# A change to a kernel

A Trainium2 kernel in raw Bass. Each change is traced through the code before it is run; then its result is given, and at the end why.

## The inputs

From the reference program:

~~~python
D_MODEL = 1024
BATCH = 1
SEQ = 256
DEPTH = 1
N_HEADS = 16
N_KV_GROUPS = 4
HEADS_PER_GROUP = N_HEADS // N_KV_GROUPS
D_QK = 96
D_V = 64
CMP_BLOCK = 32
CMP_STRIDE = 16
CMP_HIDDEN = 256
SLC_BLOCK = 64
SLC_TOPN = 16
SLC_QUERY_BLOCK = 64
WINDOW = 512
WIN_QUERY_BLOCK = 128
ATTN_SCALE = D_QK ** -0.5
FORCE_BONUS = 1e6
N_BUCKETS = 32
MAX_DISTANCE = 128
CONV_CHANNELS = D_MODEL
CONV_WIDTH = 31
PEER_HEADS = 8
PEER_NKEYS = 128
PEER_EXPERTS = PEER_NKEYS * PEER_NKEYS
PEER_DQ = 256
PEER_TOPK = 16
PEER_TOKEN_BLOCK = 128
Q_COLS = N_HEADS * D_QK
K_COLS = N_KV_GROUPS * D_QK
V_COLS = N_KV_GROUPS * D_V
NSA_GATE_COLS = 3 * N_HEADS
GLU_COLS = 2 * CONV_CHANNELS
MERGE_COLS = 2 * D_MODEL
IN_SPLITS = (Q_COLS, K_COLS, K_COLS, K_COLS, V_COLS, V_COLS, V_COLS, NSA_GATE_COLS, GLU_COLS, MERGE_COLS)
IN_COLS = sum(IN_SPLITS)
NORM_EPS = 1e-6
NEG_INF = -1e30
kernel_name = 'hybrid_nsa_conformer_peer_block'
~~~

The reference program's inputs, by name, type and shape:

~~~text
x: float32 [1, 256, 1024]
c: float32 [1, 1024]
w_ada: float32 [1, 1024, 6144]
b_ada: float32 [1, 6144]
g_pre_mix: float32 [1, 1024]
g_post_mix: float32 [1, 1024]
g_pre_ffn: float32 [1, 1024]
g_post_ffn: float32 [1, 1024]
rel_table: float32 [32, 16]
w_in: float32 [1, 1024, 7600]
cmp_w1k: float32 [1, 3072, 256]
cmp_w2k: float32 [1, 256, 96]
cmp_pos_k: float32 [1, 32, 96]
cmp_w1v: float32 [1, 2048, 256]
cmp_w2v: float32 [1, 256, 64]
cmp_pos_v: float32 [1, 32, 64]
w_attn_out: float32 [1, 1024, 1024]
conv_w: float32 [1, 31, 1, 1024]
conv_b: float32 [1, 1024]
conv_ln_g: float32 [1, 1024]
conv_ln_b: float32 [1, 1024]
w_conv_out: float32 [1, 1024, 1024]
w_out: float32 [1, 1024, 1024]
peer_wq: float32 [1, 1024, 2048]
peer_subkeys: float32 [1, 8, 2, 128, 128]
peer_u: float32 [1, 16384, 1024]
peer_v: float32 [1, 16384, 1024]
~~~

## The kernel

This version passes the check below. Parts that the changes do not touch are left out, as marked.

~~~python
from contextlib import ExitStack
import numpy as np
import concourse.bass as bass
from concourse import mybir
F32 = mybir.dt.float32
F32R = mybir.dt.float32r
I32 = mybir.dt.int32
U32 = mybir.dt.uint32
ALU = mybir.AluOpType
ACT = mybir.ActivationFunctionType
AX = mybir.AxisListType.X
P = 128
D = 1024
DT = D // P
SEQ = 256
TT = SEQ // P
HEADS = 16
GROUPS = 4
REP = HEADS // GROUPS
DQK = 96
DV = 64
CMP_L = 32
CMP_ST = 16
NCMP = SEQ // CMP_ST - 1
NBLK = SEQ // CMP_ST
NCG = GROUPS * NBLK - 1
HID = 256
SCALE = DQK ** -0.5
BUCKETS = 32
MAXDIST = 128
TAPS = 31
PADT = TAPS - 1
PH = 8
NK = 128
TOPK = 16
NE = PH * TOPK
REV = 2 * SEQ - 1
EPS = 1e-6
NEG = -1e30
RING = 4
SPLITS = 2
ROUND = 8
CH = 8
CPT = NE // CH
SEG = 4
UNITS = TT * CPT // SEG
T_GLU, T_MERGE, T_GROUP, T_V, T_CO, T_AO, T_OUT, T_WQ, TILES = 0, 16, 32, 64, 72, 80, 88, 96, 112
T_PLAIN = T_WQ + 4
C_BADA, C_GPM, C_GOM, C_GPF, C_GOF, C_CB, C_LG, C_LB, C_CW = 0, 48, 56, 64, 72, 80, 88, 96, 104
NCOLS = C_CW + TAPS * DT
VHALF = (2 * GROUPS * DV + 3 * HEADS) // 2
class Chain:
    def __init__(self, eng, sem):
        self.eng, self.sem, self.n, self.k = eng, sem, 0, 0
    def add(self, ins):
        ins.then_inc(self.sem, 1)
        self.k += 1
        return self.n + self.k
    def link(self, ins):
        self.eng.wait_ge(self.sem, self.add(ins))
    def enter(self, i, per):
        self.base, self.per = self.n + self.k, per
        self.n, self.k = self.base + i * per, 0
    def leave(self, times):
        assert self.k == self.per, self.k
        self.n, self.k = self.base + self.per * times, 0
def build(nc, a, out):
    ctx = ExitStack()
    with ctx:
        def sb(name, shape, dt=F32):
            return ctx.enter_context(nc.sbuf_tensor(name, shape, dt))
        def sem(name):
            return ctx.enter_context(nc.semaphore(name))
        arena = sb("arena", [P, 16, D])
        ring = arena[:, 0:RING, :]
# ... lines 76 to 81 left out
        w1 = arena[:, 8:16, :].rearrange("p a b -> p (a b)").rearrange("p (l n) -> p l n", n=HID)
        urow = arena[:, 8:16, :]
        def vrow(s):
            return arena[:, (s + 4) % CH, :]
# ... lines 86 to 94 left out
        V = sb("V", [P, TT, 2 * GROUPS * DV])
# ... lines 96 to 98 left out
        yf = y[:, :, :].rearrange("p a b -> p (a b)")
        swork = yf[:, 0:512].rearrange("p (m k) -> p m k", k=NK)
        cand = yf[:, 512:1024].rearrange("p (h c) -> p h c", h=2)
        cwork = yf[:, 1024:1536].rearrange("p (h c) -> p h c", h=2)
        oneh = yf[:, 1536:2048].rearrange("p (e c) -> p e c", c=TOPK)
        sig = sb("sig", [P, 2 * DT, SEQ])
        h2 = sig[:, 0:8, :].rearrange("p a b -> p (a b)").rearrange("p (t d) -> p t d", t=TT)
        tb = arena[:, 8:12, :].rearrange("p a b -> p (a b)").rearrange("p (h t) -> p h t", h=HEADS)
        qf = qT[:, :, :].rearrange("p a b -> p (a b)")
        ohc = qf[0:BUCKETS + 1, 0:NCMP * SEQ].rearrange("p (n t) -> p n t", n=NCMP)
        rows = [qf[:, v * D:(v + 1) * D] for v in range(3)] + [V[:, :, :].rearrange("p a b -> p (a b)")]
        query = qT[:, 0:4, :]
        h2T = qT[:, 4:12, :]
        sc = sb("sc", [P, 4096])
        xs = sc[:, 0:2048].rearrange("p (t d) -> p t d", t=TT)
        ohr = sc[0:BUCKETS + 1, 2048:2560]
        cact = sc[:, 3072:4096]
        kcA, kcB, vcAB = (sc[:, 1024 * i:1024 * i + 1024] for i in range(3))
        attn = xs
        ssb = sc[:, :].rearrange("p (t m k) -> p t m k", t=TT, k=NK)
        S_ = sb("S", [P, 2 * 2 * SEQ])
        S = S_[:, :].rearrange("p (u b t) -> p u b t", u=2, b=2)
        revsb = S_[0:HEADS, 0:512]
        wide = S_[:, :].rearrange("p (j t) -> p j t", j=DT)
        junk = sc[:, 0:1024]
        PT = sb("PT", [P, 2, 512])
# ... lines 125 to 127 left out
        cols = sb("cols", [P, NCOLS])
# ... lines 129 to 132 left out
        table = sb("table", [BUCKETS + 1, HEADS])
# ... lines 134 to 141 left out
        tbc = sb("tbc", [P, TT, HEADS, NCMP])
# ... lines 143 to 145 left out
        Z = sb("Z", [P, 2, REP, 3])
# ... lines 147 to 158 left out
        EU = SEG * CH
# ... lines 160 to 176 left out
        pb = ctx.enter_context(nc.psum_tensor("pb", [P, 8, 512], F32))
        s_x, s_c, s_cols, s_tbl, s_oh, s_small = (sem(n) for n in
                                                  ("x_in", "c_in", "cols_in", "table_in", "onehot_in", "small_in"))
        ring_in = [sem(f"ring_in{i}") for i in range(RING)]
        ada_in1 = [sem(f"ada_in1_{i}") for i in range(8)]
        ada_in = [sem(f"ada_in{i}") for i in range(8)]
        ada_more = [sem(f"ada_more{i}") for i in range(8)]
        rev_out, tb_in, w1_in, sub_in = sem("rev_out"), sem("tb_in"), sem("w1_in"), sem("sub_in")
        ring_used, ada_used = sem("ring_used"), sem("ada_used")
        w_hi, w_lo, x_hi, x_lo = sem("w_hi"), sem("w_lo"), sem("x_hi"), sem("x_lo")
        g_const, g_rowok, g_chain = sem("g_const"), sem("g_rowok"), sem("g_chain")
        a_c, a_ss, a_std, a_rev, a_cmpb = (sem(n) for n in ("a_c", "a_ss", "a_std", "a_rev", "a_cmpb"))
        a_evac, a_v, a_gk, a_hk, a_kc, a_gv, a_hv, a_vc, a_stdc, a_z = (
            sem(n) for n in ("a_evac", "a_v", "a_gk", "a_hk", "a_kc", "a_gv", "a_hv", "a_vc", "a_stdc", "a_z"))
        p_tk, p_tv = sem("p_tk"), sem("p_tv")
        a_cexp, a_exp, a_pt, a_pct, a_at, a_row, a_h2T, a_q, a_wexp = (
            sem(n) for n in ("a_cexp", "a_exp", "a_pt", "a_pct", "a_at", "a_row", "a_h2T", "a_q", "a_wexp"))
        a_s = sem("a_s")
        a_turn, a_gl, a_dg = sem("a_turn"), sem("a_gl"), sem("a_dg")
        p_rev, p_cmpb, p_xT, p_mean, p_var, p_hk, p_kc, p_hv, p_vc = (
            sem(n) for n in ("p_rev", "p_cmpb", "p_xT", "p_mean", "p_var", "p_hk", "p_kc",
                             "p_hv", "p_vc"))
        p_cs, p_s, p_t, p_ct, p_o, p_at, p_ao, p_row, p_out, p_h2T, p_q, p_sc = (
            sem(n) for n in ("p_cs", "p_s", "p_t", "p_ct", "p_o", "p_at", "p_ao", "p_row", "p_out", "p_h2T",
                             "p_q", "p_sc"))
        v_chain, v_xs, v_hT, v_y, v_vec, v_pos, v_yc, v_sq, v_yn, v_zb = (
            sem(n) for n in ("v_chain", "v_xs", "v_hT", "v_y", "v_vec", "v_pos", "v_yc", "v_sq", "v_yn", "v_zb"))
        v_cs, v_csub, v_st, v_mx, v_coef, v_o, v_at, v_m, v_row, v_x2, v_h2 = (
            sem(n) for n in ("v_cs", "v_csub", "v_st", "v_mx", "v_coef", "v_o", "v_at", "v_m", "v_row", "v_x2",
                             "v_h2"))
# ... lines 207 to 211 left out
        rev_dram = nc.dram_tensor("rev_scratch", (HEADS, P, REV), F32).ap()
        def unit_keys(n):
            tt, h = divmod(n, HEADS)
            return tt, h, h // REP, h % REP, P * (tt + 1)
        NU = TT * HEADS
        block = ctx.enter_context(nc.Block())
        @block.sync
        def _(sp):
            sp.dma_start(cact, a["c"].partition_broadcast(P)).then_inc(s_c, 16)
            for s in range(8):
                sp.dma_start(adaw0[:, s, :], a["w_ada"][s]).then_inc(ada_in[s], 16)
            sp.dma_start(cols[:, :], a["cols"]).then_inc(s_cols, 16)
            sp.dma_start(x[:, :, :], a["x"].rearrange("(t p) d -> p t d", p=P)).then_inc(s_x, 16)
            for s in range(8):
                sp.dma_start(adaw[:, s, :], a["w_ada"][8 + s]).then_inc(ada_in1[s], 16)
            sp.dma_start(table[0:BUCKETS, :], a["rel_table"]).then_inc(s_tbl, 16)
            for s in range(RING):
                sp.wait_ge(ada_used, s + 1)
                sp.dma_start(ring[:, s, :], a["w_stream"][s]).then_inc(ring_in[s], 16)
            sp.dma_start(ohr, a["onehot_rev"]).then_inc(s_oh, 16)
            sp.dma_start(ohc, a["onehot_cmp"]).then_inc(s_oh, 16)
            sp.dma_start(posk[:, :], a["pos_k"]).then_inc(s_small, 16)
            sp.dma_start(posv[:, :], a["pos_v"]).then_inc(s_small, 16)
            sp.dma_start(w2k[:, :, :], a["w2k"]).then_inc(s_small, 16)
            sp.dma_start(w2v[:, :, :], a["w2v"]).then_inc(s_small, 16)
            with sp.Fori(1, T_PLAIN // RING + 1) as r:
                for s in range(RING):
                    sp.wait_ge(w_lo, (r - 1) * RING + s + 1)
                    sp.dma_start(ring[:, s, :], a["w_stream"][r * RING + s]).then_inc(ring_in[s], 16)
            with sp.Fori(T_PLAIN // RING + 1, TILES // RING) as r:
                for s in range(RING):
                    sp.wait_ge(ring_used, (r - 1) * RING + s + 1)
                    sp.dma_start(ring[:, s, :], a["w_stream"][r * RING + s]).then_inc(ring_in[s], 16)
            for t in range(TT):
                sp.wait_ge(v_out, t + 1)
                sp.dma_start(out[t * P:(t + 1) * P, :], x[:, t, :]).then_inc(o_done, 16)
            sp.wait_ge(o_done, 16 * TT)
        @block.gpsimd
        def _(g):
            g_ch = Chain(g, g_chain)
            g_ch.link(nc.gpsimd.memset(table[BUCKETS:BUCKETS + 1, :], NEG))
            nc.gpsimd.memset(eps[:, :], EPS).then_inc(g_const, 1)
            nc.gpsimd.memset(ones[:, :], 1.0 / D).then_inc(g_const, 1)
            g_ch.link(nc.gpsimd.memset(ident[:, :], 0.0))
            nc.gpsimd.affine_select(out=ident[:, :], in_=ident[:, :], compare_op=ALU.not_equal, fill=1.0, base=0,
                                    pattern=[[-1, P]], channel_multiplier=1).then_inc(g_const, 1)
            nc.gpsimd.iota(iota16[:, :], pattern=[[1, TOPK]], base=0, channel_multiplier=0,
                           allow_small_or_imprecise_dtypes=True).then_inc(g_const, 1)
            g_ch.link(nc.gpsimd.memset(rowok[:, :], 1.0))
            nc.gpsimd.affine_select(out=rowok[:, :], in_=rowok[:, :], compare_op=ALU.is_ge, fill=0.0,
                                    base=-(CMP_L - 1), pattern=[[0, 1]], channel_multiplier=1).then_inc(g_rowok, 1)
            def split_lo(slot, tile):
                g.wait_ge(w_hi, tile + 1)
                g.sem_inc(g_turn, 1)
                nc.gpsimd.tensor_tensor(wlo[:, slot % SPLITS, :], ring[:, slot % RING, :],
                                        whi[:, slot % SPLITS, :].bitcast(F32), ALU.subtract).then_inc(w_lo, 1)
            def split_rounds(first, last):
                with g.Fori(first, last) as r:
                    for s in range(ROUND):
                        split_lo(s, r * ROUND + s)
            split_rounds(0, T_MERGE // ROUND + 1)
            g.wait_ge(a_rev, 1)
            g.dma_start(rev_dram, revsb[:, 0:REV].unsqueeze(1).broadcast_to((HEADS, P, REV))).then_inc(rev_out, 16)
            split_rounds(T_MERGE // ROUND + 1, T_V // ROUND)
            g.wait_ge(ada_used, 48)
            g.dma_start(w1[:, :, :], a["w1k"]).then_inc(w1_in, 16)
            split_rounds(T_V // ROUND, T_CO // ROUND)
            for s in range(SPLITS):
                split_lo(s, T_CO + s)
            g.wait_ge(p_hk, 1)
            g.dma_start(w1[:, 0:CMP_ST, :], a["w1v"]).then_inc(w1_in, 16)
            g.wait_ge(rev_out, 16)
            g.wait_ge(p_hv, 1)
            g.dma_start(tb, bass.AP(rev_dram.tensor, P - 1, [[REV - 1, P], [P * REV, HEADS], [1, SEQ]])
                        ).then_inc(tb_in, 16)
            for s in range(SPLITS, ROUND):
                split_lo(s, T_CO + s)
            for s in range(SPLITS):
                split_lo(s, T_AO + s)
            g.wait_ge(p_s, NU)
            g.dma_start(subk, a["subkeys"]).then_inc(sub_in, 16)
# ... lines 293 to 299 left out
            with g.Fori(0, UNITS) as k:
                g.wait_ge(v_idx, k + 1)
                g.sem_inc(g_turn, 1)
                for b in range(SEG):
                    c = k * SEG + b
                    nc.gpsimd.tensor_copy(stage[:, b, :], idx[:, c, :]).then_inc(g_staged, 1)
                    g.wait_ge(g_staged, c + 1)
                    g.sem_inc(g_turn, 1)
# ... lines 308 to 322 left out
        def _(pe):
# ... lines 324 to 327 left out
            for j in range(DT):
# ... lines 329 to 331 left out
                if j % 2:
                    last.then_inc(p_xT, 1)
            def column_tile(bank, slot, tile):
                w = slot % SPLITS
                pe.wait_ge(w_hi, tile + 1)
                for k in range(DT):
                    mm(pb[:, bank, 0:SEQ], whi[:, w, k * P:(k + 1) * P], xhi[:, k, :], start=(k == 0), stop=False)
                for k in range(DT):
                    mm(pb[:, bank, 0:SEQ], whi[:, w, k * P:(k + 1) * P], xlo[:, k, :], start=False, stop=False)
                pe.wait_ge(w_lo, tile + 1)
                for k in range(DT):
                    last = mm(pb[:, bank, 0:SEQ], wlo[:, w, k * P:(k + 1) * P], xhi[:, k, :],
                              start=False, stop=(k == DT - 1))
                last.then_inc(ring_used, 1)
            def column_round(r, first=False):
                for s in range(ROUND):
                    if not first or s >= 4:
                        pe.wait_ge(a_evac, r * ROUND + (s - 3))
                    column_tile(s % 4, s, r * ROUND + s)
            pe.wait_ge(x_lo, DT)
            column_round(0, first=True)
            column_round(1)
            pe.wait_ge(s_tbl, 16)
            pe.wait_ge(s_oh, 32)
            mm(pb[0:HEADS, 4, :], table[:, :], ohr, start=True, stop=True).then_inc(p_rev, 1)
            for t in range(TT):
                for n in range(NCMP):
                    o = (t * NCMP + n) * HEADS
                    last = mm(pb[:, 5, o:o + HEADS], ohc[:, n, t * P:(t + 1) * P], table[:, :], start=True, stop=True)
            last.then_inc(p_cmpb, 1)
            with pe.Fori(T_MERGE // ROUND, T_V // ROUND) as r:
                column_round(r)
            pe.wait_ge(a_evac, T_V)
            for k in range(DT):
                w = k % SPLITS
                pe.wait_ge(w_lo, T_V + k + 1)
                for t in range(TT):
                    for hf in range(2):
                        cols_ = slice(hf * VHALF, (hf + 1) * VHALF)
                        for xp, wp in ((xhi, whi), (xlo, whi), (xhi, wlo)):
                            last = mm(pb[:, 2 * t + hf, 0:VHALF], xp[:, k, t * P:(t + 1) * P], wp[:, w, cols_],
                                      start=(k == 0 and xp is xhi and wp is whi), stop=(k == DT - 1 and wp is wlo))
                last.then_inc(ring_used, 1)
            pe.wait_ge(v_y, 2)
            for k in range(DT):
                last = mm(pb[:, 4, 0:SEQ], ones[:, :], y[:, k, :], start=(k == 0), stop=(k == DT - 1))
            last.then_inc(p_mean, 1)
            pe.wait_ge(w1_in, 16)
            pe.wait_ge(v_pos, 4)
            for l in range(CMP_L):
                src = kcA if l < CMP_ST else kcB
                last = mm(pb[0:NCG, 5, 0:HID], src[:, l:l + (NCG - 1) * CMP_ST + 1:CMP_ST], w1[:, l, :],
                          start=(l == 0), stop=(l == CMP_L - 1))
            last.then_inc(p_hk, 1)
            pe.wait_ge(v_sq, 1)
            for k in range(DT):
                last = mm(pb[:, 4, SEQ:2 * SEQ], ones[:, :], upad[:, k, 0:SEQ], start=(k == 0), stop=(k == DT - 1))
            last.then_inc(p_var, 1)
            def hidden_transposed(u, bank):
                for hh in range(2):
                    last = nc.tensor.transpose(pb[:, bank, hh * 64:hh * 64 + NCG], htok[:, u, hh * P:(hh + 1) * P],
                                               ident[0:NCG, 0:NCG])
                return last
            pe.wait_ge(a_gk, 1)
            hidden_transposed(0, 6).then_inc(p_tk, 1)
            pe.wait_ge(w1_in, 32)
            for l in range(CMP_ST):
                last = mm(pb[0:NCG, 7, 0:HID], vcAB[:, l:l + (NCG - 1) * CMP_ST + 1:CMP_ST], w1[:, l, :],
                          start=(l == 0), stop=(l == CMP_ST - 1))
            last.then_inc(p_hv, 1)
            pe.wait_ge(a_hk, 1)
            pe.wait_ge(s_small, 64)
            for k in range(2):
                last = mm(pb[0:DQK, 6, 256:256 + NCG], w2k[:, k, :], hidk[:, k, 0:NCG], start=(k == 0), stop=(k == 1))
            last.then_inc(p_kc, 1)
            pe.wait_ge(x_lo, 2 * DT)
            pe.wait_ge(a_v, 6)
# ... lines 409 to 412 left out
            pe.wait_ge(a_gv, 1)
            hidden_transposed(1, 5).then_inc(p_tv, 1)
            pe.wait_ge(a_hv, 1)
            for g in range(GROUPS):
                for k in range(2):
                    last = mm(pb[0:NCMP, 5, 256 + g * DV:256 + (g + 1) * DV], hidv[:, k, g * NBLK:g * NBLK + NCMP],
                              w2v[:, k, :], start=(k == 0), stop=(k == 1))
            last.then_inc(p_vc, 1)
            pe.wait_ge(a_kc, 1)
            pe.wait_ge(a_vc, 1)
            pe.wait_ge(v_zb, DT)
            pe.wait_ge(a_stdc, 1)
            def cmp_scores(gi):
                tt, g = divmod(gi, GROUPS)
                if gi >= 1:
                    pe.wait_ge(v_cs, gi)
                for hh in range(REP):
                    last = mm(pb[:, 4, hh * NCMP:(hh + 1) * NCMP], qT[0:DQK, g * REP + hh, tt * P:(tt + 1) * P],
                              kcT[:, g * NBLK:g * NBLK + NCMP], start=True, stop=True)
                last.then_inc(p_cs, 1)
            def cmp_transposes(gi):
                pe.wait_ge(a_cexp, gi + 1)
                if gi >= 1:
                    pe.wait_ge(a_pct, gi)
                for hh in range(REP):
                    last = nc.tensor.transpose(pb[0:NCMP, 5, hh * P:(hh + 1) * P], Sc[:, hh, :], ident[:, :])
                last.then_inc(p_ct, 1)
            def scores(n):
                tt, h, g, hh, keys = unit_keys(n)
                if n >= 2:
                    pe.wait_ge(v_st, n - 1)
                mm(pb[:, n % 2, 0:2 * keys], qT[:, h, tt * P:(tt + 1) * P], kT[:, g, 1:3, 0:keys],
                   start=True, stop=True).then_inc(p_s, 1)
            def transposes(n):
                tt, h, g, hh, keys = unit_keys(n)
                pe.wait_ge(a_exp, 2 * (n + 1))
                if n >= 2:
                    pe.wait_ge(a_pt, n - 1)
                for b in range(2):
                    for kb in range(tt + 1):
                        o = (b * (tt + 1) + kb) * P
                        last = nc.tensor.transpose(pb[:, 2 + n % 2, o:o + P], S[:, n % 2, b, kb * P:(kb + 1) * P],
                                                   ident[:, :])
                last.then_inc(p_t, 1)
# ... lines 457 to 501 left out
            def row(v):
                pe.wait_ge(v_row, v + 1)
                if v >= 2:
                    pe.wait_ge(a_row, v - 1)
                for j in range(DT):
                    last = mm(pb[:, 2 + 2 * (v % 2) + j // 4, (j % 4) * P:(j % 4 + 1) * P], wide[:, j, :], ident[:, :],
                              start=True, stop=True)
                last.then_inc(p_row, 1)
# ... lines 510 to 534 left out
            for m in range(2 * PH + 1):
                if m < 2 * PH:
# ... lines 537 to 540 left out
                    else:
                        pe.wait_ge(ring_in[m % RING], 16 * ((T_WQ + m) // RING + 1))
                        if T_WQ + m == T_PLAIN:
                            pe.wait_ge(a_h2T, 4)
# ... lines 545 to 557 left out
            pe.sem_inc(v_free, CH // 2)
            def expert_chunk(t, b, c, first=False):
                for s in range(CH):
                    pe.wait_ge(v_in[s], c * 16 + 16)
                    pe.wait_ge(a_dg, c * CH + (s + 1))
                    for hf in range(2):
                        last = mm(pb[:, 4 + 2 * t + hf, :], diag[:, b, s, :], vrow(s)[:, hf * 512:(hf + 1) * 512],
                                  start=(first and s == 0), stop=False, skip_group_check=True)
                    last.then_inc(v_free, 1)
# ... lines 567 to 573 left out
        def _(act):
            fn = nc.scalar.activation
            def turn():
                act.sem_inc(a_turn, 1)
            act.wait_ge(s_c, 16)
            fn(cact, cact, ACT.Silu).then_inc(a_c, 1)
            act.wait_ge(s_x, 16)
            for t in range(TT):
                fn(xs[:, t, :], x[:, t, :], ACT.Square, accum_out=ss[:, t:t + 1]).then_inc(a_ss, 1)
            act.wait_ge(a_ss, TT)
            act.wait_ge(g_const, 4)
            fn(std[:, 0:TT], ss[:, 0:TT], ACT.Sqrt, scale=1.0 / D, bias=eps[:, :]).then_inc(a_std, 1)
            def evac(tile, s, dst, func):
                act.wait_ge(ring_used, tile + (s + 1))
                turn()
                fn(dst, pb[:, s % 4, 0:SEQ], func).then_inc(a_evac, 1)
            def split_hi(slot, tile):
                act.wait_ge(ring_in[slot % RING], tile_landed(slot, tile))
                if not isinstance(tile, int) or tile >= SPLITS:
                    act.wait_ge(ring_used, tile + (1 - SPLITS))
                turn()
                fn(whi[:, slot % SPLITS, :], ring[:, slot % RING, :], ACT.Copy).then_inc(w_hi, 1)
            def tile_landed(slot, tile):
                return (tile - slot % RING) * (16 // RING) + 16
            split_hi(0, 0)
            split_hi(1, 1)
            for j in range(DT):
                act.wait_ge(v_hT, j + 1)
                fn(xhi[:, j, :], y[:, j, :], ACT.Copy).then_inc(x_hi, 1)
            def ada_load(i):
                for s in range(8):
                    act.wait_ge(ada_used, (i - 1) * 8 + s + 1)
                    act.dma_start(adaw[:, s, :], a["w_ada"][i * 8 + s]).then_inc(ada_more[s], 16)
            ada_load(2)
            with act.Fori(0, T_MERGE // ROUND) as r:
                for s in range(ROUND):
                    split_hi(s + SPLITS, r * ROUND + (s + SPLITS))
                    if s % 2 == 0:
                        evac(r * ROUND, s, upad[:, r * 4 + s // 2, PADT:PADT + SEQ], ACT.Copy)
                    else:
                        evac(r * ROUND, s, y[:, r * 4 + s // 2, :], ACT.Sigmoid)
            ada_load(3)
            act.wait_ge(p_rev, 1)
            fn(revsb, pb[0:HEADS, 4, :], ACT.Copy).then_inc(a_rev, 1)
            act.wait_ge(p_cmpb, 1)
            for t in range(TT):
                o = t * NCMP * HEADS
                last = fn(tbc[:, t, :, :],
                          pb[:, 5, o:o + NCMP * HEADS].rearrange("p (n h) -> p h n", n=NCMP), ACT.Copy)
            last.then_inc(a_cmpb, 1)
            with act.Fori(0, (T_GROUP - T_MERGE) // ROUND) as r:
                for s in range(ROUND):
                    split_hi(s + SPLITS, r * ROUND + (s + SPLITS + T_MERGE))
                    evac(r * ROUND + T_MERGE, s, sig[:, r * ROUND + s, :], ACT.Sigmoid)
            for g0, g1 in ((0, 1), (1, 3), (3, GROUPS)):
                with act.Fori(g0, g1) as g:
                    for s in range(ROUND):
                        split_hi(s + SPLITS, g * ROUND + (s + SPLITS + T_GROUP))
                        if s < REP:
# ... lines 633 to 642 left out
            for t in range(TT):
                fn(V[:, t, 0:VHALF], pb[:, 2 * t, 0:VHALF], ACT.Copy).then_inc(a_v, 1)
                fn(V[:, t, VHALF:512], pb[:, 2 * t + 1, 0:512 - VHALF], ACT.Copy).then_inc(a_v, 1)
            for t in range(TT):
                fn(gates[:, t, :, :], pb[:, 2 * t + 1, 512 - VHALF:VHALF], ACT.Sigmoid).then_inc(a_v, 1)
            act.wait_ge(p_hk, 1)
            fn(htok[:, 0, :], pb[0:NCG, 5, 0:HID], ACT.Gelu_apprx_tanh).then_inc(a_gk, 1)
            act.wait_ge(p_var, 1)
            fn(stdc[:, :], pb[:, 4, SEQ:2 * SEQ], ACT.Sqrt, bias=eps[:, :]).then_inc(a_stdc, 1)
            act.wait_ge(p_tk, 1)
            fn(hidk[:, :, 0:NCG], pb[:, 6, 0:P].rearrange("p (a b) -> p a b", a=2)[:, :, 0:NCG],
               ACT.Copy).then_inc(a_hk, 1)
            act.wait_ge(v_yn, 1)
            for j in range(DT):
                fn(y[:, j, :], y[:, j, :], ACT.Silu, scale=cols[:, C_LG + j:C_LG + j + 1],
                   bias=cols[:, C_LB + j:C_LB + j + 1]).then_inc(a_z, 1)
            for j in range(DT):
                act.wait_ge(a_z, j + 1)
                fn(xhi[:, j, :], y[:, j, :], ACT.Copy).then_inc(x_hi, 1)
            act.wait_ge(p_kc, 1)
            fn(kcT[:, :], pb[0:DQK, 6, 256:256 + NCG], ACT.Copy).then_inc(a_kc, 1)
            act.wait_ge(p_hv, 1)
            fn(htok[:, 1, :], pb[0:NCG, 7, 0:HID], ACT.Gelu_apprx_tanh).then_inc(a_gv, 1)
            for s in range(ROUND):
                split_hi(s + SPLITS, T_CO + s + SPLITS)
            act.wait_ge(p_tv, 1)
            fn(hidv[:, :, 0:NCG], pb[:, 5, 0:P].rearrange("p (a b) -> p a b", a=2)[:, :, 0:NCG],
               ACT.Copy).then_inc(a_hv, 1)
            act.wait_ge(p_vc, 1)
            fn(vcv[:, :], pb[0:NCMP, 5, 256:256 + GROUPS * DV], ACT.Copy).then_inc(a_vc, 1)
            def exps(n):
                tt, h, g, hh, keys = unit_keys(n)
                gi = n // REP
                act.wait_ge(v_mx, n + 1)
                if gi >= 2 and hh == 0:
                    act.wait_ge(v_coef, gi - 1)
                for b in range(2):
                    fn(S[:, n % 2, b, 0:keys], S[:, n % 2, b, 0:keys], ACT.Exp, bias=nm[:, n % 2, b:b + 1],
                       accum_out=Z[:, gi % 2, hh, 1 + b:2 + b]).then_inc(a_exp, 1)
            for n in range(NU + 1):
# ... lines 683 to 688 left out
                if n >= 1:
# ... lines 690 to 694 left out
                    fn(PT[:, u % 2, 0:2 * P * (tt + 1)], pb[:, 2 + u % 2, 0:2 * P * (tt + 1)],
                       ACT.Copy).then_inc(a_pt, 1)
                if n < NU and n % REP == 1:
                    act.wait_ge(p_ct, gi + 1)
                    if gi >= 1:
                        act.wait_ge(p_o, gi * REP)
                    fn(PcT[0:NCMP, :], pb[0:NCMP, 5, :], ACT.Copy).then_inc(a_pct, 1)
            for t in range(TT):
                for jj in range(2):
                    act.wait_ge(p_at, 2 * t + jj + 1)
                    fn(xhi[:, 4 * jj:4 * jj + 4, t * P:(t + 1) * P],
                       pb[:, 2 + 2 * t + jj, :].rearrange("p (j t) -> p j t", j=4), ACT.Copy).then_inc(x_hi, 1)
            for s in range(ROUND):
                split_hi(s + SPLITS, T_AO + s + SPLITS)
# ... lines 709 to 712 left out
            def row(v):
                act.wait_ge(p_row, v + 1)
                fn(rows[v], pb[:, 2 + 2 * (v % 2):4 + 2 * (v % 2), :].rearrange("p a b -> p (a b)"),
                   ACT.Copy).then_inc(a_row, 1)
# ... lines 717 to 752 left out
            def unit_exp(k):
                act.wait_ge(v_wsub, k + 1)
                fn(wgt[:, SEG * k:SEG * (k + 1), :], wgt[:, SEG * k:SEG * (k + 1), :], ACT.Exp).then_inc(a_wexp, 1)
# ... lines 756 to 774 left out
        def _(dve):
            V_ = nc.vector
            ch = Chain(dve, v_chain)
            dve.sem_inc(u_free, CH)
            def ada_part(i, landed, n, w=adaw):
                for s in range(8):
                    dve.wait_ge(landed[s], n * 16 + 16)
                    V_.tensor_tensor_reduce(out=w[:, s, :], in0=w[:, s, :], in1=cact, scale=1.0, scalar=0.0,
                                            op0=ALU.mult, op1=ALU.add, accum_out=modst[:, s:s + 1]
                                            ).then_inc(ada_used, 1)
                dve.wait_ge(ada_used, i * 8 + 8)
                ch.link(V_.tensor_tensor(mod[:, bass.ds(i * 8, 8)], modst[:, :], cols[:, bass.ds(i * 8 + C_BADA, 8)], ALU.add))
            dve.wait_ge(a_c, 1)
            dve.wait_ge(s_cols, 16)
            ada_part(0, ada_in, 0, adaw0)
            dve.wait_ge(a_std, 1)
            ch.link(V_.reciprocal(rstd[:, 0:TT], std[:, 0:TT]))
            for t in range(TT):
                V_.tensor_scalar(xs[:, t, :], x[:, t, :], rstd[:, t:t + 1], None, ALU.mult).then_inc(v_xs, 1)
            ada_part(1, ada_in1, 0)
            def split_x(j, n):
                dve.wait_ge(x_hi, n + 1)
                V_.tensor_tensor(xlo[:, j, :], y[:, j, :], xhi[:, j, :].bitcast(F32), ALU.subtract).then_inc(x_lo, 1)
            ch.link(V_.scalar_tensor_tensor(out=A1[:, :], in0=mod[:, 8:16], scalar=1.0, in1=cols[:, C_GPM:C_GPM + DT],
                                            op0=ALU.add, op1=ALU.mult))
            for j in range(DT):
                dve.wait_ge(p_xT, j // 2 + 1)
                o = (j % 2) * SEQ
                V_.tensor_scalar(y[:, j, :], pb[:, 4 + j // 2, o:o + SEQ], A1[:, j:j + 1], mod[:, j:j + 1],
# ... lines 804 to 840 left out
            ch.link(V_.tensor_tensor(vec4[:, 3, :], mod[:, 40:48], cols[:, C_GOF:C_GOF + DT], ALU.mult))
            dve.wait_ge(a_evac, T_V)
            dve.wait_ge(s_small, 64)
            dve.wait_ge(v_hT, DT)
            def blocks(v):
                return v.rearrange("p (c l) -> p c l", l=CMP_ST)
            for dst, half in ((kcA, 0), (kcB, 1)):
                V_.tensor_tensor(dst.rearrange("p (g c l) -> p g c l", g=GROUPS, l=CMP_ST),
                                 kT[:, :, 0, :].rearrange("p g (c l) -> p g c l", l=CMP_ST),
                                 posk[:, half * CMP_ST:(half + 1) * CMP_ST].unsqueeze(1).unsqueeze(1).broadcast_to(
                                     (P, GROUPS, NBLK, CMP_ST)), ALU.add).then_inc(v_pos, 1)
            n = GROUPS * NBLK
            V_.tensor_tensor(blocks(vcAB[0:DV, :]), blocks(vcf[0:DV, :]),
                             posv[0:DV, :].unsqueeze(1).broadcast_to((DV, n, CMP_ST)), ALU.add).then_inc(v_pos, 1)
            V_.tensor_tensor(blocks(vcAB[DV:P, 0:(n - 1) * CMP_ST]), blocks(vcf[DV:P, CMP_ST:]),
                             posv[DV:P, :].unsqueeze(1).broadcast_to((DV, n - 1, CMP_ST)), ALU.add).then_inc(v_pos, 1)
            dve.wait_ge(p_mean, 1)
            ch.link(V_.tensor_tensor(y[:, :, :], y[:, :, :],
                                     pb[:, 4, 0:SEQ].unsqueeze(1).broadcast_to((P, DT, SEQ)), ALU.subtract))
            V_.tensor_tensor(upad[:, :, 0:SEQ], y[:, :, :], y[:, :, :], ALU.mult).then_inc(v_sq, 1)
            dve.wait_ge(a_stdc, 1)
            ch.link(V_.reciprocal(stdc[:, :], stdc[:, :]))
            dve.wait_ge(v_sq, 1)
            V_.tensor_tensor(y[:, :, :], y[:, :, :], stdc[:, :].unsqueeze(1).broadcast_to((P, DT, SEQ)),
                             ALU.mult).then_inc(v_yn, 1)
            for j in range(DT):
                split_x(j, DT + j)
            dve.wait_ge(a_v, 6)
            dve.wait_ge(g_rowok, 1)
            ch.add(V_.tensor_scalar(gates[:, 0, 0, :], gates[:, 0, 0, :], rowok[:, :], None, ALU.mult))
            for j in range(DT):
                dve.wait_ge(ring_used, T_CO + j + 1)
                V_.tensor_tensor(upad[:, j, 0:SEQ], pb[:, j % 4, 0:SEQ], sig[:, DT + j, :], ALU.mult).then_inc(v_zb, 1)
            dve.wait_ge(tb_in, 16)
            dve.wait_ge(a_cmpb, 1)
            dve.wait_ge(p_vc, 1)
            def cmp_logits(gi):
                tt, g = divmod(gi, GROUPS)
                dve.wait_ge(p_cs, gi + 1)
                if gi >= 1:
                    dve.wait_ge(p_ct, gi)
                V_.scalar_tensor_tensor(out=Sc[:, :, :],
                                        in0=pb[:, 4, 0:REP * NCMP].rearrange("p (h n) -> p h n", h=REP),
                                        scalar=SCALE, in1=tbc[:, tt, g * REP:(g + 1) * REP, :],
                                        op0=ALU.mult, op1=ALU.add).then_inc(v_cs, 1)
                dve.wait_ge(v_cs, gi + 1)
                ch.link(V_.tensor_reduce(nmc[:, :], Sc[:, :, :], AX, ALU.max))
                V_.tensor_tensor(Sc[:, :, :], Sc[:, :, :], nmc[:, :].unsqueeze(2).broadcast_to((P, REP, NCMP)),
                                 ALU.subtract).then_inc(v_csub, 1)
            def logits(n):
                tt, h, g, hh, keys = unit_keys(n)
                dve.wait_ge(p_s, n + 1)
                if n >= 2:
                    dve.wait_ge(p_t, n - 1)
                V_.scalar_tensor_tensor(out=S[:, n % 2, :, 0:keys],
                                        in0=pb[:, n % 2, 0:2 * keys].rearrange("p (b t) -> p b t", b=2),
                                        scalar=SCALE,
                                        in1=tb[:, h, SEQ - keys:SEQ].unsqueeze(1).broadcast_to((P, 2, keys)),
                                        op0=ALU.mult, op1=ALU.add).then_inc(v_st, 1)
                dve.wait_ge(v_st, n + 1)
                V_.tensor_reduce(nm[:, n % 2, :], S[:, n % 2, :, 0:keys], AX, ALU.max, negate=True).then_inc(v_mx, 1)
            def combine(gi):
                tt, g = divmod(gi, GROUPS)
# ... lines 904 to 909 left out
                for pr in range(2):
                    dve.wait_ge(p_o, REP * gi + 2 * (pr + 1))
                    V_.tensor_tensor(otmp[:, pr, :].rearrange("p (c d) -> p c d", d=DV),
                                     pb[:, 6 + pr, 0:6 * DV].rearrange("p (c d) -> p c d", d=DV),
                                     coef[:, 2 * pr:2 * pr + 2, :].rearrange("p h b -> p (h b)").unsqueeze(2)
                                     .broadcast_to((P, 6, DV)), ALU.mult).then_inc(v_o, 1)
                for pr in range(2):
                    dve.wait_ge(v_o, 2 * gi + pr + 1)
# ... lines 918 to 934 left out
            def row(v):
                if v:
                    dve.wait_ge(p_row, v)
                else:
                    dve.wait_ge(p_t, NU)
                V_.tensor_copy(wide, vec4[:, v, :].unsqueeze(2).broadcast_to((P, DT, P))).then_inc(v_row, 1)
            for t in range(TT):
                for jj in range(2):
# ... lines 943 to 958 left out
            dve.wait_ge(a_row, 1)
            dve.wait_ge(a_std, 2)
            ch.link(V_.reciprocal(rstd[:, 2:4], std[:, 2:4]))
            for t in range(TT):
# ... lines 963 to 1024 left out
            def weights(k):
                return wgt[:, SEG * k:SEG * (k + 1), :].rearrange("p a b -> p (a b)").rearrange(
                    "p (h k) -> p h k", h=2)
            def softmax_sum(k):
                w = weights(k)
                dve.wait_ge(a_wexp, k + 1)
                ch.link(V_.tensor_reduce(wsum[:, :], w, AX, ALU.add))
                ch.link(V_.reciprocal(wsum[:, :], wsum[:, :]))
                ch.link(V_.tensor_tensor(w, w, wsum[:, :].unsqueeze(2).broadcast_to((P, 2, TOPK)), ALU.mult))
# ... lines 1034 to 1050 left out
            for t in range(TT):
                dve.wait_ge(a_std, 4 + t)
                ch.link(V_.reciprocal(rstd[:, 6 + t:7 + t], std[:, 6 + t:7 + t]))
                ch.link(V_.scalar_tensor_tensor(out=tmp, in0=pb[:, 4 + 2 * t:6 + 2 * t, :].rearrange("p a b -> p (a b)"),
# ... lines 1055 to 1058 left out
def bucket(dist):
    exact = BUCKETS // 2
    nf = np.maximum(dist, 1).astype(np.float32)
    big = exact + (np.log(nf / np.float32(exact)) / np.float32(np.log(MAXDIST / exact)) * np.float32(BUCKETS - exact)).astype(np.int32)
    b = np.where(dist < exact, dist, np.minimum(big, BUCKETS - 1))
    return np.where(dist < 0, BUCKETS, b)
def onehot(dist):
    return (bucket(dist)[None] == np.arange(BUCKETS + 1).reshape((-1,) + (1,) * dist.ndim)).astype(np.float32)
def column_tiles(w, width):
    n = w.shape[1] // width
    t = np.zeros((n, P, DT, P), w.dtype)
    t[:, :, :, 0:width] = w.reshape(DT, P, n, width).transpose(2, 1, 0, 3)
    return t.reshape(n, P, D)
def rows128(v):
    return np.concatenate([v, np.zeros((P - v.shape[0],) + v.shape[1:], v.dtype)], axis=0)
def kernel(**inputs):
# ... lines 1075 to 1081 left out
    vc2 = np.tile(vc.reshape(D, GROUPS, 1, DV), (1, 1, 2, 1)).reshape(D, GROUPS * P)
# ... lines 1083 to 1090 left out
        stream += [q_t[g * REP:(g + 1) * REP], kc_t[g:g + 1], ks_t[g:g + 1], kw_t[g:g + 1], vc_t[g:g + 1]]
    stream += [vtile, column_tiles(f["w_conv_out"][0], P), column_tiles(f["w_attn_out"][0], P),
               f["w_out"][0].reshape(DT, P, D), column_tiles(f["peer_wq"][0], P)]
    def col(v):
        return v.reshape(-1, P).T
    cols = np.concatenate([col(f[n][0]) for n in ("b_ada", "g_pre_mix", "g_post_mix", "g_pre_ffn", "g_post_ffn",
                                                  "conv_b", "conv_ln_g", "conv_ln_b")]
                          + [f["conv_w"][0, :, 0, :].reshape(TAPS, DT, P).transpose(2, 1, 0).reshape(P, -1)], axis=1)
    j = np.arange(512)
    n = np.arange(NCMP)
    t = np.arange(SEQ)
    arrays = {
        "x": f["x"][0], "c": f["c"][0],
        "w_ada": f["w_ada"][0].T.reshape(48, P, D),
        "w_stream": np.concatenate(stream, axis=0),
        "cols": cols,
        "rel_table": f["rel_table"],
        "onehot_rev": onehot(SEQ - 1 - j),
        "onehot_cmp": onehot(t[None, :] - (n[:, None] * CMP_ST + CMP_L - 1)),
        "w1k": rows128(f["cmp_w1k"][0].reshape(CMP_L, DQK, HID).transpose(1, 0, 2)),
        "w1v": f["cmp_w1v"][0].reshape(2, CMP_ST, DV, HID).transpose(0, 2, 1, 3).reshape(P, CMP_ST, HID),
        "w2k": f["cmp_w2k"][0].reshape(2, P, DQK).transpose(1, 0, 2),
        "w2v": f["cmp_w2v"][0].reshape(2, P, DV).transpose(1, 0, 2),
        "pos_k": rows128(f["cmp_pos_k"][0].T),
        "pos_v": f["cmp_pos_v"][0].reshape(2, CMP_ST, DV).transpose(0, 2, 1).reshape(P, CMP_ST),
        "subkeys": f["peer_subkeys"][0].reshape(2 * PH, NK, P).transpose(2, 0, 1),
        "peer_u": f["peer_u"][0], "peer_v": f["peer_v"][0],
    }
    nc = _bacc.Bacc("TRN2", target_bir_lowering=False, num_devices=1)
    feed, aps = {}, {}
    for name, v in arrays.items():
        v = np.ascontiguousarray(v)
        feed[f"in_{name}"] = v
        aps[name] = nc.dram_tensor(f"in_{name}", v.shape, mybir.dt.from_np(v.dtype), kind="ExternalInput").ap()
    o = nc.dram_tensor("out_y", (SEQ, D), F32, kind="ExternalOutput").ap()
# ... lines 1126 to 1129 left out
~~~

## The check

Each version is built for the chip and then run in the instruction-level simulator with its race detector on. The run must end, and the outputs must be finite and agree with the reference within bounds. A version can fail by a data race, a semaphore race, a deadlock, NaN or inf, wrong values, a read of memory that it has not written, or a refusal by the build. The simulator fills memory that was never written with NaN and refuses most reads of bytes that still belong to an earlier tile.

## Change 1, to the kernel above

~~~diff
--- before.py
+++ after.py
@@ -23,6 +23,7 @@
 CMP_ST = 16
 NCMP = SEQ // CMP_ST - 1
 NBLK = SEQ // CMP_ST
+NFAR = (P - CMP_L) // CMP_ST + 1
 NCG = GROUPS * NBLK - 1
 HID = 256
 SCALE = DQK ** -0.5
@@ -46,6 +47,7 @@
 UNITS = TT * CPT // SEG
 T_GLU, T_MERGE, T_GROUP, T_V, T_CO, T_AO, T_OUT, T_WQ, TILES = 0, 16, 32, 64, 72, 80, 88, 96, 112
 T_PLAIN = T_WQ + 4
+T_REV, T_W1 = 28, 76
 C_BADA, C_GPM, C_GOM, C_GPF, C_GOF, C_CB, C_LG, C_LB, C_CW = 0, 48, 56, 64, 72, 80, 88, 96, 104
 NCOLS = C_CW + TAPS * DT
 VHALF = (2 * GROUPS * DV + 3 * HEADS) // 2
@@ -105,7 +107,6 @@
         h2 = sig[:, 0:8, :].rearrange("p a b -> p (a b)").rearrange("p (t d) -> p t d", t=TT)
         tb = arena[:, 8:12, :].rearrange("p a b -> p (a b)").rearrange("p (h t) -> p h t", h=HEADS)
         qf = qT[:, :, :].rearrange("p a b -> p (a b)")
-        ohc = qf[0:BUCKETS + 1, 0:NCMP * SEQ].rearrange("p (n t) -> p n t", n=NCMP)
         rows = [qf[:, v * D:(v + 1) * D] for v in range(3)] + [V[:, :, :].rearrange("p a b -> p (a b)")]
         query = qT[:, 0:4, :]
         h2T = qT[:, 4:12, :]
@@ -185,16 +186,16 @@
         ring_used, ada_used = sem("ring_used"), sem("ada_used")
         w_hi, w_lo, x_hi, x_lo = sem("w_hi"), sem("w_lo"), sem("x_hi"), sem("x_lo")
         g_const, g_rowok, g_chain = sem("g_const"), sem("g_rowok"), sem("g_chain")
-        a_c, a_ss, a_std, a_rev, a_cmpb = (sem(n) for n in ("a_c", "a_ss", "a_std", "a_rev", "a_cmpb"))
+        a_c, a_ss, a_std, a_rev = (sem(n) for n in ("a_c", "a_ss", "a_std", "a_rev"))
         a_evac, a_v, a_gk, a_hk, a_kc, a_gv, a_hv, a_vc, a_stdc, a_z = (
             sem(n) for n in ("a_evac", "a_v", "a_gk", "a_hk", "a_kc", "a_gv", "a_hv", "a_vc", "a_stdc", "a_z"))
-        p_tk, p_tv = sem("p_tk"), sem("p_tv")
+        p_tk, p_tv, w1v_in = sem("p_tk"), sem("p_tv"), sem("w1v_in")
         a_cexp, a_exp, a_pt, a_pct, a_at, a_row, a_h2T, a_q, a_wexp = (
             sem(n) for n in ("a_cexp", "a_exp", "a_pt", "a_pct", "a_at", "a_row", "a_h2T", "a_q", "a_wexp"))
         a_s = sem("a_s")
         a_turn, a_gl, a_dg = sem("a_turn"), sem("a_gl"), sem("a_dg")
-        p_rev, p_cmpb, p_xT, p_mean, p_var, p_hk, p_kc, p_hv, p_vc = (
-            sem(n) for n in ("p_rev", "p_cmpb", "p_xT", "p_mean", "p_var", "p_hk", "p_kc",
+        p_rev, p_xT, p_mean, p_var, p_hk, p_kc, p_hv, p_vc = (
+            sem(n) for n in ("p_rev", "p_xT", "p_mean", "p_var", "p_hk", "p_kc",
                              "p_hv", "p_vc"))
         p_cs, p_s, p_t, p_ct, p_o, p_at, p_ao, p_row, p_out, p_h2T, p_q, p_sc = (
             sem(n) for n in ("p_cs", "p_s", "p_t", "p_ct", "p_o", "p_at", "p_ao", "p_row", "p_out", "p_h2T",
@@ -218,9 +219,9 @@
         @block.sync
         def _(sp):
             sp.dma_start(cact, a["c"].partition_broadcast(P)).then_inc(s_c, 16)
+            sp.dma_start(cols[:, :], a["cols"]).then_inc(s_cols, 16)
             for s in range(8):
                 sp.dma_start(adaw0[:, s, :], a["w_ada"][s]).then_inc(ada_in[s], 16)
-            sp.dma_start(cols[:, :], a["cols"]).then_inc(s_cols, 16)
             sp.dma_start(x[:, :, :], a["x"].rearrange("(t p) d -> p t d", p=P)).then_inc(s_x, 16)
             for s in range(8):
                 sp.dma_start(adaw[:, s, :], a["w_ada"][8 + s]).then_inc(ada_in1[s], 16)
@@ -229,15 +230,32 @@
                 sp.wait_ge(ada_used, s + 1)
                 sp.dma_start(ring[:, s, :], a["w_stream"][s]).then_inc(ring_in[s], 16)
             sp.dma_start(ohr, a["onehot_rev"]).then_inc(s_oh, 16)
-            sp.dma_start(ohc, a["onehot_cmp"]).then_inc(s_oh, 16)
             sp.dma_start(posk[:, :], a["pos_k"]).then_inc(s_small, 16)
             sp.dma_start(posv[:, :], a["pos_v"]).then_inc(s_small, 16)
             sp.dma_start(w2k[:, :, :], a["w2k"]).then_inc(s_small, 16)
             sp.dma_start(w2v[:, :, :], a["w2v"]).then_inc(s_small, 16)
-            with sp.Fori(1, T_PLAIN // RING + 1) as r:
-                for s in range(RING):
-                    sp.wait_ge(w_lo, (r - 1) * RING + s + 1)
-                    sp.dma_start(ring[:, s, :], a["w_stream"][r * RING + s]).then_inc(ring_in[s], 16)
+            def load(r, s):
+                sp.wait_ge(w_lo, (r - 1) * RING + s + 1)
+                sp.dma_start(ring[:, s, :], a["w_stream"][r * RING + s]).then_inc(ring_in[s], 16)
+            def load_rounds(first, last):
+                with sp.Fori(first, last) as r:
+                    for s in range(RING):
+                        load(r, s)
+            load_rounds(1, T_REV // RING)
+            sp.wait_ge(a_rev, 1)
+            for i in range(8):
+                load(T_REV // RING + i // RING, i % RING)
+                hs = slice(2 * i, 2 * i + 2)
+                sp.dma_start(rev_dram[hs], revsb[hs, 0:REV].unsqueeze(1).broadcast_to((2, P, REV))
+                             ).then_inc(rev_out, 16)
+            load_rounds(T_REV // RING + 2, T_W1 // RING)
+            for i in range(8):
+                load(T_W1 // RING + i // RING, i % RING)
+                if i == 0:
+                    sp.wait_ge(ada_used, 48)
+                ls = slice(i * CMP_L // 8, (i + 1) * CMP_L // 8)
+                sp.dma_start(w1[:, ls, :], a["w1k"][:, ls, :]).then_inc(w1_in, 16)
+            load_rounds(T_W1 // RING + 2, T_PLAIN // RING + 1)
             with sp.Fori(T_PLAIN // RING + 1, TILES // RING) as r:
                 for s in range(RING):
                     sp.wait_ge(ring_used, (r - 1) * RING + s + 1)
@@ -257,6 +275,7 @@
                                     pattern=[[-1, P]], channel_multiplier=1).then_inc(g_const, 1)
             nc.gpsimd.iota(iota16[:, :], pattern=[[1, TOPK]], base=0, channel_multiplier=0,
                            allow_small_or_imprecise_dtypes=True).then_inc(g_const, 1)
+            nc.gpsimd.memset(tbc[:, 0, :, NFAR:NCMP], NEG).then_inc(g_rowok, 1)
             g_ch.link(nc.gpsimd.memset(rowok[:, :], 1.0))
             nc.gpsimd.affine_select(out=rowok[:, :], in_=rowok[:, :], compare_op=ALU.is_ge, fill=0.0,
                                     base=-(CMP_L - 1), pattern=[[0, 1]], channel_multiplier=1).then_inc(g_rowok, 1)
@@ -269,18 +288,13 @@
                 with g.Fori(first, last) as r:
                     for s in range(ROUND):
                         split_lo(s, r * ROUND + s)
-            split_rounds(0, T_MERGE // ROUND + 1)
-            g.wait_ge(a_rev, 1)
-            g.dma_start(rev_dram, revsb[:, 0:REV].unsqueeze(1).broadcast_to((HEADS, P, REV))).then_inc(rev_out, 16)
-            split_rounds(T_MERGE // ROUND + 1, T_V // ROUND)
-            g.wait_ge(ada_used, 48)
-            g.dma_start(w1[:, :, :], a["w1k"]).then_inc(w1_in, 16)
+            split_rounds(0, T_V // ROUND)
             split_rounds(T_V // ROUND, T_CO // ROUND)
             for s in range(SPLITS):
                 split_lo(s, T_CO + s)
             g.wait_ge(p_hk, 1)
-            g.dma_start(w1[:, 0:CMP_ST, :], a["w1v"]).then_inc(w1_in, 16)
-            g.wait_ge(rev_out, 16)
+            g.dma_start(w1[:, 0:CMP_ST, :], a["w1v"]).then_inc(w1v_in, 16)
+            g.wait_ge(rev_out, 128)
             g.wait_ge(p_hv, 1)
             g.dma_start(tb, bass.AP(rev_dram.tensor, P - 1, [[REV - 1, P], [P * REV, HEADS], [1, SEQ]])
                         ).then_inc(tb_in, 16)
@@ -352,13 +366,8 @@
             column_round(0, first=True)
             column_round(1)
             pe.wait_ge(s_tbl, 16)
-            pe.wait_ge(s_oh, 32)
+            pe.wait_ge(s_oh, 16)
             mm(pb[0:HEADS, 4, :], table[:, :], ohr, start=True, stop=True).then_inc(p_rev, 1)
-            for t in range(TT):
-                for n in range(NCMP):
-                    o = (t * NCMP + n) * HEADS
-                    last = mm(pb[:, 5, o:o + HEADS], ohc[:, n, t * P:(t + 1) * P], table[:, :], start=True, stop=True)
-            last.then_inc(p_cmpb, 1)
             with pe.Fori(T_MERGE // ROUND, T_V // ROUND) as r:
                 column_round(r)
             pe.wait_ge(a_evac, T_V)
@@ -376,7 +385,7 @@
             for k in range(DT):
                 last = mm(pb[:, 4, 0:SEQ], ones[:, :], y[:, k, :], start=(k == 0), stop=(k == DT - 1))
             last.then_inc(p_mean, 1)
-            pe.wait_ge(w1_in, 16)
+            pe.wait_ge(w1_in, 128)
             pe.wait_ge(v_pos, 4)
             for l in range(CMP_L):
                 src = kcA if l < CMP_ST else kcB
@@ -394,7 +403,7 @@
                 return last
             pe.wait_ge(a_gk, 1)
             hidden_transposed(0, 6).then_inc(p_tk, 1)
-            pe.wait_ge(w1_in, 32)
+            pe.wait_ge(w1v_in, 16)
             for l in range(CMP_ST):
                 last = mm(pb[0:NCG, 7, 0:HID], vcAB[:, l:l + (NCG - 1) * CMP_ST + 1:CMP_ST], w1[:, l, :],
                           start=(l == 0), stop=(l == CMP_ST - 1))
@@ -615,12 +624,6 @@
             ada_load(3)
             act.wait_ge(p_rev, 1)
             fn(revsb, pb[0:HEADS, 4, :], ACT.Copy).then_inc(a_rev, 1)
-            act.wait_ge(p_cmpb, 1)
-            for t in range(TT):
-                o = t * NCMP * HEADS
-                last = fn(tbc[:, t, :, :],
-                          pb[:, 5, o:o + NCMP * HEADS].rearrange("p (n h) -> p h n", n=NCMP), ACT.Copy)
-            last.then_inc(a_cmpb, 1)
             with act.Fori(0, (T_GROUP - T_MERGE) // ROUND) as r:
                 for s in range(ROUND):
                     split_hi(s + SPLITS, r * ROUND + (s + SPLITS + T_MERGE))
@@ -866,13 +869,16 @@
             for j in range(DT):
                 split_x(j, DT + j)
             dve.wait_ge(a_v, 6)
-            dve.wait_ge(g_rowok, 1)
+            dve.wait_ge(g_rowok, 2)
             ch.add(V_.tensor_scalar(gates[:, 0, 0, :], gates[:, 0, 0, :], rowok[:, :], None, ALU.mult))
             for j in range(DT):
                 dve.wait_ge(ring_used, T_CO + j + 1)
                 V_.tensor_tensor(upad[:, j, 0:SEQ], pb[:, j % 4, 0:SEQ], sig[:, DT + j, :], ALU.mult).then_inc(v_zb, 1)
             dve.wait_ge(tb_in, 16)
-            dve.wait_ge(a_cmpb, 1)
+            dve.wait_ge(g_rowok, 2)
+            for tt, n in ((0, NFAR), (1, NCMP)):
+                o = P - tt * P + CMP_L - 1
+                ch.link(V_.tensor_copy(tbc[:, tt, :, 0:n], tb[:, :, o:o + (n - 1) * CMP_ST + 1:CMP_ST]))
             dve.wait_ge(p_vc, 1)
             def cmp_logits(gi):
                 tt, g = divmod(gi, GROUPS)
@@ -1097,8 +1103,6 @@
                                                   "conv_b", "conv_ln_g", "conv_ln_b")]
                           + [f["conv_w"][0, :, 0, :].reshape(TAPS, DT, P).transpose(2, 1, 0).reshape(P, -1)], axis=1)
     j = np.arange(512)
-    n = np.arange(NCMP)
-    t = np.arange(SEQ)
     arrays = {
         "x": f["x"][0], "c": f["c"][0],
         "w_ada": f["w_ada"][0].T.reshape(48, P, D),
@@ -1106,7 +1110,6 @@
         "cols": cols,
         "rel_table": f["rel_table"],
         "onehot_rev": onehot(SEQ - 1 - j),
-        "onehot_cmp": onehot(t[None, :] - (n[:, None] * CMP_ST + CMP_L - 1)),
         "w1k": rows128(f["cmp_w1k"][0].reshape(CMP_L, DQK, HID).transpose(1, 0, 2)),
         "w1v": f["cmp_w1v"][0].reshape(2, CMP_ST, DV, HID).transpose(0, 2, 1, 3).reshape(P, CMP_ST, HID),
         "w2k": f["cmp_w2k"][0].reshape(2, P, DQK).transpose(1, 0, 2),
~~~

### Trace

1. Hunks, in diff order.
 - Constants: adds `NFAR = (P - CMP_L) // CMP_ST + 1` = (128-32)//16+1 = 7, `T_REV` = 28 and `T_W1` = 76.
 - Drops `ohc`, a view of `qT`.
 - Semaphores: drops `a_cmpb` and `p_cmpb`, adds `w1v_in`.
 - SP: `cols` load goes before the `adaw0` loads; the `ohc` load goes; the ring loop is cut up. Eight `rev_dram` stores (`rev_out`) and eight `w1` loads (`w1_in`) are interleaved with ring loads.
 - GpSimd: adds a memset of `tbc[:, 0, :, 7:15]` on `g_rowok`; drops its rev store and w1k load; w1v now counts on `w1v_in`; `rev_out` wait becomes 128.
 - PE: `s_oh` wait 16; compressed-bias matmuls into bank 5 removed; `w1_in` wait 128; `w1v_in` wait 16.
 - ACT: evacuation of bank 5 to `tbc` removed.
 - DVE: `g_rowok` waits become 2; two strided copies from `tb` to `tbc`.
 - Host: `onehot_cmp` removed.

2. `cols` move. `s_cols` still has one increment of 16 and DVE waits on 16 before `ada_part(0, ...)`. Only the issue position changes. Closed.

3. Are the new `tbc` values right? The `tb` load reads element 127 + 510p + 65408h + t. In a rev row of pitch 511 at row p, this is column 127 - p + t. `onehot(SEQ - 1 - j)` makes that distance 255 - (127 - p + t) = 128 + p - t. The removed array used distance 128·tt + p - (16n + 31), so the needed column is 128 - 128·tt + 31 + 16n, which is `o` plus 16n.
 - tt = 0: o = 159, n = 0..6, last column 255.
 - tt = 1: o = 31, n = 0..14, last column 255.
 - For tt = 0, n = 7 the distance is p - 143, negative for every p ≤ 127, so `NEG` is the right fill.
 Both sides of each copy are [128, 16, n]. Values and bounds agree.

4. Who writes `tbc` before `cmp_logits` reads it? `nc.gpsimd.memset(tbc[:, 0, :, NFAR:NCMP], NEG).then_inc(g_rowok, 1)` writes columns 7..14 of tt = 0; the DVE copies write the rest, each under `ch.link`, which waits on its completion. `g_rowok` collects two increments and both printed waits ask for 2, so no wait is met by one of the two alone. The memset is SBUF only, legal on GpSimd. The copies follow `dve.wait_ge(tb_in, 16)`. Every byte is written first.

5. Removed PE and ACT blocks: the waits that leave are `p_cmpb` on ACT, `a_cmpb` on DVE, and half of `s_oh`. Bank 5 is next written by the hidden-layer matmuls, and its removed reader no longer exists. Bank 4 is read into `revsb` by ACT before its later `a_evac` increments; PE waits for `a_evac` of `T_V` before the mean matmuls rewrite that bank. ScalarE's queue is strict FIFO per the Trainium skill's PSUM page, and the `a_evac` wait is attached to later ACT instructions. No protection seems to be lost here.

6. Rev stores. `sp.wait_ge(a_rev, 1)` comes after `load_rounds(1, 7)`, tiles 4 to 27. Could that block `a_rev`? ACT before `a_rev` splits at most tile 17 (r = 1, s = 7: 8 + 9). Tile 17 is r = 4, s = 1 in SP and waits `w_lo` ≥ 14, reachable. PE's `p_rev` needs column rounds 0 and 1, `s_tbl` and `s_oh` = 16, all issued earlier. So `a_rev` arrives. Afterwards i = 0..7 loads tiles 28..35, each followed by a two-partition store. Eight stores give 128, and GpSimd waits for the full 128 before reading `rev_dram`, as the Trainium skill's DMA page requires. `revsb` is overwritten by `logits`, which sits after `tb_in`, itself after `rev_out`. Closed.

7. SP ring coverage: rounds 1..6, then 7 and 8 (tiles 28..35), `load_rounds(9, 19)` (36..75), rounds 19 and 20 (76..83), `load_rounds(21, 26)` (84..103). This equals the old range 1..25. Each tile is loaded once.

8. The w1k loads. The lines are `load(T_W1 // RING + i // RING, i % RING)` and then `sp.dma_start(w1[:, ls, :], a["w1k"][:, ls, :]).then_inc(w1_in, 16)`. `load` starts with `sp.wait_ge(w_lo, (r - 1) * RING + s + 1)`. By hand:
 - i = 0: r = 19, s = 0, `w_lo` ≥ 73, tile 76; then `ada_used` ≥ 48; w1 rows 0..3.
 - i = 1: `w_lo` ≥ 74, tile 77; rows 4..7.
 - i = 2: `w_lo` ≥ 75, tile 78; rows 8..11.
 - i = 7: r = 20, s = 3, `w_lo` ≥ 80, tile 83; rows 28..31.
 Question: does `w_lo` reach 75..80 without w1k?

9. GpSimd's side. `split_rounds(0, T_V // ROUND)` runs r = 0..7, tiles 0..63, `w_lo` = 64. `split_rounds(T_V // ROUND, T_CO // ROUND)` runs r = 8, tiles 64..71, `w_lo` = 72. Then `for s in range(SPLITS): split_lo(s, T_CO + s)` does tiles 72 and 73, `w_lo` = 74. The next instruction is `g.wait_ge(p_hk, 1)`. The next `split_lo`, for `T_CO + 2`, comes only after `p_hk`, `rev_out` ≥ 128, `p_hv` and the `tb` load. So `w_lo` stays at 74 until `p_hk`.

10. PE's side. `p_hk` is incremented by the last of the `CMP_L` matmuls, which stand behind `pe.wait_ge(w1_in, 128)`. That count needs all eight w1k pieces. SP can issue only i = 0 and i = 1, giving 32, before it halts at i = 2 on `w_lo` ≥ 75. The cycle: SP waits for GpSimd's split of tile 74; GpSimd waits for PE's `p_hk`; PE waits for SP's pieces 2..7.

11. Can anything break the cycle? The only printed increment of `w_lo` is in `split_lo`, one per tile, on GpSimd; the left-out GpSimd lines 293-299 stand after the blocked wait. `w1_in` has no other printed source, since GpSimd's w1k load is removed and w1v moved to `w1v_in`. The DVE and ACT gaps are not read, but an extra `w_lo` increment there would upset the per-tile counts. In the earlier code one GpSimd DMA supplied all of w1k before the `p_hk` wait, and SP's stall at tile 78 was harmless. The finding stands and does not depend on timing.

12. Does SP get that far? `w_lo` 73 and 74 need tiles 72 and 73 high-split, which needs `ring_used` 71 and 72, the V tiles consumed by PE ahead of its w1 wait. The ACT lines doing those splits lie in a gap (633-642), yet the later printed loop starts at `T_CO + SPLITS` = 74, so they precede it. `ada_used` 48 was formerly awaited by GpSimd at `w_lo` = 64, so it does not depend on tiles past that point. Even an earlier halt would be a hang too.

13. w1v: written after `p_hk`, with its own semaphore; no overlap with w1k reads. It is never reached.

14. Weighing: the bias rewrite, the rev stores and the semaphore split hold on the printed lines. The interleaving of w1k with ring loads from tile 78 on makes a three-engine wait cycle, certain on every schedule. No data race or wrong value appears before it. The forecast is a deadlock, with SP at `w_lo` ≥ 75, GpSimd at `p_hk` and PE at `w1_in` ≥ 128.

Verdict before the run: it deadlocks (chance of passing: 3 in 100).

### Result

The version deadlocked.

~~~text
DeadlockException: Deadlock detected!
simulate(): machine quiescent with 18 timeline(s) still parked — deadlock:
  core 0 I-1796: parked on SemWait { wait: SyncWait { sync_type: semaphore, id: 136, ant_name: Some("w1_in"), wait_mode: sem_ge_imm, wait_value: Some(128), wait_reg: None }, receive_overhead_ns: 12 }
  core 0 I-220: parked on SemWait { wait: SyncWait { sync_type: semaphore, id: 141, ant_name: Some("w_lo"), wait_mode: sem_ge_imm, wait_value: Some(75), wait_reg: None }, receive_overhead_ns: 0 }
  core 0 I-4397: parked on SemWait { wait: SyncWait { sync_type: semaphore, id: 181, ant_name: Some("p_hk"), wait_mode: sem_ge_imm, wait_value: Some(1), wait_reg: None }, receive_overhead_ns: 8 }
[cut]
~~~

## Trying a fix

Steps 8 to 10 found this cycle: I-1796 is PE at `w1_in` 128, I-220 SP at `w_lo` 75; I-4397, numbered after PE's, is ACT's own wait at `p_hk`, and GpSimd's is in the rest, which is cut. All eight pieces must be issued by `w_lo` 74, so `T_W1`, a multiple of 4, may be at most 68.

~~~diff
--- before.py
+++ after.py
@@ -48,5 +48,5 @@
 T_GLU, T_MERGE, T_GROUP, T_V, T_CO, T_AO, T_OUT, T_WQ, TILES = 0, 16, 32, 64, 72, 80, 88, 96, 112
 T_PLAIN = T_WQ + 4
-T_REV, T_W1 = 28, 76
+T_REV, T_W1 = 28, 68
 C_BADA, C_GPM, C_GOM, C_GPF, C_GOF, C_CB, C_LG, C_LB, C_CW = 0, 48, 56, 64, 72, 80, 88, 96, 104
 NCOLS = C_CW + TAPS * DT
~~~

The pieces now follow tiles 68 to 75, whose waits ask for `w_lo` 65 to 72, all reached before `p_hk`. Ring rounds still cover 1 to 25 once each. SP's new stop at `ada_used` 48 comes after `w_lo` 65, while the passing kernel waited for it at 64, so likely nothing later feeds it. The risk left is a race or wrong bias in the `rev_dram` and `tbc` rewrite that the deadlock hid. Chance of passing: 88 in 100.

The patched version passed the check.

The run confirms that moving the pieces clears the deadlock; the patched version was not run on a chip. The patch cures the fault and keeps the interleaving. It gives up the later placement: the `ada_used` wait of 48 now stands before tile 69's load, where it stood before tile 77's. Issuing pieces 2 to 7 ahead of tile 78's `load` would also serve. The reordered `cols` load and the `tbc` rewrite passed together, with no run testing either alone.

## Why change 1 failed

A counted wait on the path to an increment must be met by increments that do not themselves need it. The rule is in the code's own waits. Before the change, GpSimd issued w1k itself, ahead of its stop, so SP's stall on the ring held nothing that PE needed.

A chip would stop too (not run): the Trainium skill's page on hangs lists an unsatisfiable set of semaphore waits as a cause.

The trace in hindsight. Steps 8 to 10 decided it, and they hold. Step 12 rested on left-out ACT lines for the splits up to tile 73. The park at 75 settles that, since SP had passed 73 and 74, and also passed the `ada_used` wait of 48. Step 11's doubt about a hidden `w_lo` increment is settled likewise. The `tbc` copies in steps 3 and 4 come after the stop; the patched version keeps them and passed.

To carry over. When loads are interleaved into a queue that already waits on another engine's counter, compute each load's inherited wait value and compare it with the value at which that engine stops for the loads' own consumer.
